# A change to a kernel

A Trainium2 kernel in raw Bass. Each change is traced through the code before it is run; then its result is given, and at the end why.

## The inputs

From the reference program:

~~~python
D_MODEL = 1024
BATCH = 1
SEQ = 512
DEPTH = 1
CHUNK = 64
EPS = 1e-6
A_HEADS = 8
A_KV_HEADS = 2
A_HEAD_DIM = 64
A_GROUP = A_HEADS // A_KV_HEADS
A_WINDOW = 128
A_WINDOW_CHUNKS = A_WINDOW // CHUNK
REL_BUCKETS = 32
REL_MAX_DIST = 128
B_HEADS = 4
B_KEY_DIM = 128
B_VAL_DIM = 128
B_CONV = 4
B_CONV_CH = 2 * B_HEADS * B_KEY_DIM + B_HEADS * B_VAL_DIM
MEM_LEN = 256
X_HEADS = 4
X_HEAD_DIM = 128
N_GROUPS = 4
EXPERTS_PER_GROUP = 8
N_EXPERTS = N_GROUPS * EXPERTS_PER_GROUP
TOP_K_IN_GROUP = 2
D_EXPERT = 256
IN_SIZES = (A_HEADS * A_HEAD_DIM, A_KV_HEADS * A_HEAD_DIM, A_KV_HEADS * A_HEAD_DIM,
            B_HEADS * B_KEY_DIM, B_HEADS * B_KEY_DIM, B_HEADS * B_VAL_DIM, B_HEADS * B_VAL_DIM,
            B_HEADS, B_HEADS, D_MODEL, D_MODEL)
IN_COLS = sum(IN_SIZES)
kernel_name = "hybrid_swa_gdn_hmoe_block"
~~~

The reference program's inputs, by name, type and shape:

~~~text
x: float32 [1, 512, 1024]
mem: float32 [1, 256, 1024]
rel_bias_table: float32 [32, 8]
norm_mix_g: float32 [1, 1024]
w_in: float32 [1, 1024, 4872]
a_sink: float32 [1, 8]
b_conv_w: float32 [1, 4, 1536]
b_A_log: float32 [1, 4]
b_dt_bias: float32 [1, 4]
b_norm_g: float32 [1, 128]
w_up_a: float32 [1, 512, 1024]
w_up_b: float32 [1, 512, 1024]
w_out: float32 [1, 1024, 1024]
norm_x_g: float32 [1, 1024]
norm_mem_g: float32 [1, 1024]
w_cq: float32 [1, 1024, 512]
w_ck: float32 [1, 1024, 512]
w_cv: float32 [1, 1024, 512]
w_co: float32 [1, 512, 1024]
norm_ffn_g: float32 [1, 1024]
w_group_router: float32 [1, 1024, 4]
b_group_router: float32 [1, 4]
w_expert_router: float32 [1, 1024, 32]
b_expert_router: float32 [1, 32]
w_exp_gate: float32 [1, 32, 1024, 256]
w_exp_up: float32 [1, 32, 1024, 256]
w_exp_down: float32 [1, 32, 256, 1024]
norm_final_g: float32 [1024]
~~~

## The kernel

This version passes the check below. Parts that the changes do not touch are left out, as marked.

~~~python
import itertools
from contextlib import ExitStack
import numpy as np
import concourse.bass as bass
from concourse import mybir
F32 = mybir.dt.float32
F32R = mybir.dt.float32r
I32 = mybir.dt.int32
ALU = mybir.AluOpType
ACT = mybir.ActivationFunctionType
AX = mybir.AxisListType.X
P = 128
# ... lines 13 to 20 left out
B_HEADS = 4
# ... lines 22 to 90 left out
def pieces_after(job):
    k = job[0]
    if k in ("kk", "tv") and job[1] % 2:
# ... lines 94 to 97 left out
def job_order():
# ... lines 99 to 109 left out
    jobs += [("ak",), ("av",)] + [("aq", j) for j in range(4)]
    def chunk_pair(a, b):
        out = []
        for kind in ("G", "kk", "tA", "qk", "tk", "tAT", "tv"):
# ... lines 114 to 119 left out
        for c in (a, b):
            out += [("u", c)] + [("o1", c)] * (c > 0) + [("S", c)] * (c < NT - 1) + [("o2", c)]
        return out
    delta = chunk_pair(0, 1) + chunk_pair(2, 3)
    pieces = [("gp", f, kk) if kk < KD - 1 else ("ga", f) for f in range(8) for kk in range(KD)]
    for job in delta:
# ... lines 126 to 131 left out
    pt = [[("pt", t, g) for g in range(4 if t else 2)] for t in range(NT)]
    jobs += sc[0] + [("gb", 0)] + sc[1] + [("gb", 1), ("gb", 2)] + pt[0] + sc[2] + [("gb", 3), ("pv", 0)]
    jobs += pt[1] + sc[3] + [("gb", 4)] + [("ty", c) for c in range(NT)] + [("pv", 1)] + pt[2] + [("gb", 5), ("pv", 2), ("gb", 6), ("gb", 7)]
    jobs += pt[3] + [("hT", "mem", t, q) for t in range(NM) for q in range(2)] + [("pv", 3)]
# ... lines 136 to 142 left out
    jobs += [("ck", 0, 0), turn[1][3], ("ck", 0, 1), ("ck", 1, 0), ("cq", 0), ("cq", 1), ("ck", 1, 1)] + [("xs", t, 0) for t in range(NT)]
    jobs += [("cq", 2), ("xp", 0, 0), ("xp", 1, 0), ("cq", 3), ("xw", 0), ("xw", 1)]
    jobs += [("xs", 0, 1), ("xs", 1, 1), ("xp", 2, 0), ("xp", 3, 0), ("xs", 2, 1), ("xw", 2), ("xw", 3), ("xp", 0, 1), ("xp", 1, 1), ("xv", 0)]
    jobs += [("xs", 3, 1), ("xp", 2, 1), ("xv", 1), ("co", 0, 0), ("xv", 2), ("co", 1, 0), ("xp", 3, 1), ("co", 0, 1), ("xv", 3)]
    turn = [[("hT", "ffn", t, q) for q in range(2)] for t in range(NT)]
    jobs += [turn[0][0], ("co", 1, 1), turn[0][1], turn[1][0], ("co", 2, 0), turn[1][1], ("rt", 0), ("co", 2, 1), ("rt", 1), ("pos", 0)]
    jobs += turn[2] + [("co", 3, 0), ("pos", 1), ("rt", 2), ("hT", "ffn", 3, 0), ("co", 3, 1), ("ra", 3), ("kr", 0), ("hT", "ffn", 3, 1), ("pos", 2), ("kr", 1), ("rt", 3)]
    jobs += [("g0", 0), ("g0", 1), ("pos", 3), ("g0", 2), ("g0", 3), ("ls",), ("gt",), ("most",)]
    return jobs
PARTIAL = ("gp", "wp", "g0", "ra", "xw")
# ... lines 153 to 159 stand in the diff
def split(job):
    return job[0] in ("conv", "z", "ak", "aq", "gp", "ga", "gb", "ua", "ub", "wp", "wo", "cq", "co")
def low_in_place(c):
    return c[0] in ("ua", "ub") or c == ("wo", 0) or (c[0] == "w_in" and (c[1] < C_BQ or c[1] >= C_GA))
def emptied_by(job):
    if job == ("g0", NT - 1):
        return "act"
    if job[0] in PARTIAL or job[0] == "kr":
        return None
    if job in COPIED_BY_DVE:
        return "dve"
    return "act" if job[0] in ON_ACT or job[:2] == ("hT", "ffn") else "dve"
def chunks_of(job):
# ... lines 173 to 177 left out
    if k == "aq":
        return [("w_in", C_AQ + 128 * (job[1] // 2))]
    if k in ("ak", "av"):
        return [("w_in", C_AK)]
    if k in ("gp", "ga"):
        return [("w_in", C_GA + 256 * (job[1] // 2))]
    if k == "gb":
# ... lines 185 to 193 left out
    if k == "cq":
        return [("cq", 256 * (job[1] // 2))]
# ... lines 196 to 198 left out
def program(nc, x, mem, rel_bias_table, norm_mix_g, w_in, a_sink, b_conv_w, b_A_log, b_dt_bias, b_norm_g,
# ... lines 200 to 206 left out
        for n, job in enumerate(j for j in jobs if emptied_by(j) == who):
            nth[job] = n + 1
    xmax_count, xsum_count, count = {}, {}, 0
    sums_after = {("xs", t, 0): [("xs", t - 1, 0)] * (t > 0) + [("xs", t, 0)] * (t == NT - 1) for t in range(NT)}
    sums_after |= {("xp", 2, 0): [("xs", 0, 1)], ("xs", 2, 1): [("xs", 1, 1), ("xs", 2, 1)], ("xs", 3, 1): [("xs", 3, 1)]}
    for job in jobs:
        if job[0] == "xs":
# ... lines 214 to 217 left out
    for job in jobs:
# ... lines 219 to 224 left out
    for job in jobs:
# ... lines 226 to 230 left out
    said = {("w_in", C_GB + 256): ("o2", NT - 1), ("ub", 0): ("cv", 0), ("cq", 0): ("wo", 1, 3), ("co", 512): ("xs", 3, 1)}
    for n in range(2, 7):
        said["w_in", C_BQ + 256 * n if n < 6 else C_BZ + 256] = ("conv", 2 * n - 3)
    for n, job in enumerate((("kk", 0), ("PX", 0, 1), ("kk", 2), ("PX", 2, 1))):
# ... lines 235 to 238 left out
    low_at = {("gb", 3) if job == ("gb", 2) else job: m for job, m in split_at.items()}
# ... lines 240 to 242 left out
    for n, job in enumerate(jobs):
        gates, routes = at["G", 0] <= n <= at["ga", 7], n >= at["ra", LAST_TILE]
        if job[0] in ("gp", "ga"):
# ... lines 246 to 252 left out
        elif job[0] in LATE_BANKS:
# ... lines 254 to 257 left out
        if job[0] in ("wp", "xw", "ra"):
            unfinished.add(bank_index[job])
        elif job[0] in ("wo", "xv") or job == ("rt", LAST_TILE):
# ... lines 261 to 267 left out
    with ExitStack() as ctx:
        def sb(name, shape, dt=F32):
            return ctx.enter_context(nc.sbuf_tensor(name, shape, dt))
        def sem(name):
            return ctx.enter_context(nc.semaphore(name))
        bank = ctx.enter_context(nc.psum_tensor("bank", [P, BANKS, 512], F32))
        xres = sb("xres", [P, NT, D])
# ... lines 275 to 306 left out
        zs = cut(NT * T, "p (i h d) -> p i h d", i=NT, h=B_HEADS)
# ... lines 308 to 311 left out
        av = cut(NT * P, "p (i t) -> p i t", i=NT)
        bias = rows[:, :, :].rearrange("p t d -> p (t d)")[:, 0:A_HEADS * A_KEYS].rearrange("p (h k) -> p h k", h=A_HEADS)
        o_flat = cut(2 * T)
        o_sb = [o_flat[:, T * c:T * c + T].rearrange("p (h l) -> p h l", h=B_HEADS) for c in range(2)]
# ... lines 316 to 318 left out
        work = {}
        work["a"] = work["w"] = cut(2 * T, "p (b h l) -> p b h l", b=2, h=B_HEADS)
        u_sb = cut(T, "p (h l) -> p h l", h=B_HEADS)
        state = cut(T, "p (h l) -> p h l", h=B_HEADS)
        xres_flat = xres[:, :, :].rearrange("p t d -> p (t d)")
        mem_rows = hT[:, 0:4, :].rearrange("p (m k) t -> p m (k t)", m=NM)
        for home, names in ((xres_flat, ("x", "at", "e", "bgk")),
                            (hT[:, :, :].rearrange("p k t -> p (k t)"), ("xt", "bv", "kd", "aqk"))):
            cut = cutter(home, KD * T)
            for name in names:
                work[name] = cut(2 * T, "p (b h l) -> p b h l", b=2, h=B_HEADS)
        work["p"] = work["e"]
        cut = cutter(rows[:, :, :].rearrange("p t d -> p (t d)"), 2 * D, A_HEADS * A_KEYS)
        diagonal, inverse, solved = cut(2 * TURN * B_HEADS), cut(P), cut(P, "p (k u r) -> p k u r", k=4, u=2)
        product = inverse.rearrange("p (k u r) -> p k u r", k=4, u=2)
        turned_rows = hT[:, :, :].rearrange("p k t -> p (k t)")[:, 0:2 * (32 * BLOCK + BLOCK)]
        o_sb += [work["bgk"][:, b] for b in range(2)]
# ... lines 336 to 339 left out
        ss_rows = [akT, av[:, :, :].rearrange("p i t -> p (i t)")]
# ... lines 341 to 368 left out
        a_log, dt_b = cut(B_HEADS), cut(B_HEADS)
# ... lines 370 to 376 left out
        rk16, neg_a, o_scale, one, neg_half = cut(16), cut(B_HEADS), cut(16), cut(1), cut(1)
# ... lines 378 to 390 left out
        before = cut(160, "p (t e) -> p t e", t=NT + 1)
# ... lines 392 to 414 left out
        def over_heads(m):
            return m.rearrange("p (o l) -> p o l", o=1).to_broadcast([P, B_HEADS, P])
        def per_head(s, c, n=P):
            return s[:, 4 * c:4 * c + 4].rearrange("p (h o) -> p h o", o=1).to_broadcast([P, B_HEADS, n])
# ... lines 419 to 429 left out
        done = sem("done")
# ... lines 431 to 442 left out
        silu_ready, sq_ready = sem("silu_ready"), sem("sq_ready")
        zth_ready, z_ready, zs_ready = sem("zth_ready"), sem("z_ready"), sem("zs_ready")
        ab_ready, ab_exp = sem("ab_ready"), sem("ab_exp")
        g_ready = sem("g_ready")
        cum_ready, cum_exp = sem("cum_ready"), sem("cum_exp")
        coef_ready = sem("coef_ready")
        diff_ready, dec_exp, dec_ready = sem("diff_ready"), sem("dec_exp"), sem("dec_ready")
# ... lines 450 to 456 stand in the diff
        merged_ready = sem("merged_ready")
        res_ready = sem("res_ready")
        grp_ready, grp_exp = sem("grp_ready"), sem("grp_exp")
        before_ready = sem("before_ready")
        oh_ready, slots_ready = sem("oh_ready"), sem("slots_ready")
        listed, list_ready, idx_ready = sem("listed"), sem("list_ready"), sem("idx_ready")
        w_rt_ready, ffn_rstd, dest_ready = sem("w_rt_ready"), sem("ffn_rstd"), sem("dest_ready")
# ... lines 464 to 480 left out
        step = {k: sem("step_" + k) for k in ("act", "dve", "pool")}
        def steps(eng, own):
# ... lines 483 to 486 left out
            def mark(ins, s=own):
                ins.then_inc(s, 1)
                count(s)
            def after(ins, s=own):
                ins.then_inc(s, 1)
                eng.wait_ge(s, count(s))
            def tell(s):
                eng.sem_inc(s, 1)
                count(s)
            return after, mark, tell, counted
        def job_done(eng, job):
            eng.wait_ge(done, at[job] + 1)
# ... lines 499 to 502 left out
        def chunk_free(eng, c):
            if c in part_of and not low_in_place(c):
                eng.wait_ge(w_lo, part_of[c] + 1)
            else:
                job_done(eng, last_use[c])
        def parts_free(eng, m):
            if before_part(m):
                job_done(eng, last_use[before_part(m)])
# ... lines 511 to 528 left out
        def half_bank(o, n):
            return o[:, 0:B_HEADS * P // 2].rearrange("p (h m b) -> p h m b", h=B_HEADS, b=LEVELS[n])
# ... lines 531 to 540 left out
        HALF = P // 2
# ... lines 542 to 551 left out
        small = [
            (cst[:, P:K_SLOT], consts[:, P:K_SLOT]), (rt[:, RT_SLOT:RT_SLOT + CAP + 2 * NT + 1], consts[:, K_SLOT:K_ALL]), (table[0:BUCKETS, :], rel_bias_table),
            (sink, everywhere(a_sink, A_HEADS)), (a_log, everywhere(b_A_log, B_HEADS)),
            (dt_b, everywhere(b_dt_bias, B_HEADS)), (gain_b, everywhere(b_norm_g, P)),
# ... lines 556 to 583 left out
        def chunk_source(c, lo):
# ... lines 585 to 590 left out
            w, width = {"w_in": (w_in, 256), "ub": (w_up_b, 512), "ck": (w_ck, 256),
                        "cv": (w_cv, 256), "cq": (w_cq, 256), "co": (w_co, 512)}[kind]
# ... lines 593 to 604 left out
        def _(sp):
# ... lines 606 to 612 left out
            for n, c in enumerate(chunks):
# ... lines 614 to 618 left out
                for v, j in itertools.product(range(2), range(2)) if interleaved(c) else []:
                    dst = chunk(c).rearrange("p (k j v c) -> p k j v c", j=2, v=2, c=HALF)[:, :, j, v, :]
                    src = w_in[0, :, c[1] + 256 * v + HALF * j:c[1] + 256 * v + HALF * j + HALF].rearrange("(k p) c -> p k c", p=P)
                    sp.dma_start(dst, src).then_inc(chunk_in[n % RING], 16)
                for lo in (0, HALF) if not interleaved(c) else []:
                    dst, src = chunk(c)[lo:lo + HALF, :].rearrange("p (k c) -> p k c", k=4 if c[0] in ("ua", "ub", "wo", "co") else 8), chunk_source(c, lo)
                    if n == 0:
                        dst, src = dst[:, 4:KD], src[:, 4:KD]
                    sp.dma_start(dst, src).then_inc(chunk_in[n % RING], 16)
                if n == RING - 1:
                    for dst, src in small:
                        sp.dma_start(dst, src).then_inc(small_in, 16)
                if n == RING + 1:
                    for dst, src in late:
                        sp.dma_start(dst, src).then_inc(late_in, 16)
                if n == place[("w_in", C_GB + 768)]:
                    job_done(sp, ("o2", NT - 1))
                    sp.dma_start(mem_rows, mem[0].rearrange("(t p) d -> p t d", p=P)).then_inc(mem_in, 16)
                if n == place[("ub", 512)]:
                    job_done(sp, ("pt", NT - 1, 3))
                    for t in range(NT):
                        sp.dma_start(xres[:, t, :], x[0, t * P:(t + 1) * P, :]).then_inc(x_in[t], 16)
                if n == place[("cq", 0)]:
# ... lines 642 to 644 left out
                if n == place[("co", 0)]:
                    job_done(sp, ("ck", 1, 1))
                    for i in range(3):
                        load_part(1, i)
            job_done(sp, ("cq", X_HEADS - 1))
# ... lines 650 to 654 left out
            job_done(sp, ("xs", NT - 1, 1))
            load_part(2, 0)
            job_done(sp, ("xv", NT - 1))
            load_part(2, 1)
            job_done(sp, ("co", NT - 1, 1))
# ... lines 660 to 701 left out
        def _(pool):
            after, _, _, _ = steps(pool, step["pool"])
            after(pool.memset(w_ab[:, :, 8:32], 0.0), cleared)
            after(pool.memset(neg_half, -0.5))
            def low_part(m):
# ... lines 707 to 711 left out
                for kk in range(0, KD, 2):
                    low, full, high = [by_row(tile)[:, kk:kk + 2, split_columns(c)] for tile in (low_of_chunk(c), chunk(c), high_of_chunk(c).bitcast(F32))]
                    after(pool.tensor_tensor(low, full, high, ALU.subtract), w_lo if kk == KD - 2 else step["pool"])
# ... lines 715 to 718 left out
            def totals(c):
                pool.wait_ge(oh_ready, 2 * c + 2)
                after(pool.tensor_tensor(before[:, c + 1, :], before[:, c, :], oh[2][:, c, :], ALU.add), before_ready)
                for j in range(2):
                    after(pool.tensor_scalar(dest_of[j][:, c, :], oh[j][:, c, :], dest_id[:, j * NT + c:j * NT + c + 1], None, ALU.mult), dest_ready if j else step["pool"])
            lead = chunk(split_chunks[0])
            pool.wait_ge(diag_ready, NT)
            for n in range(4):
                s = slice(n * CHUNK_W // 4, (n + 1) * CHUNK_W // 4)
                pool.wait_ge((lead_hi, w_hi)[n // 2], 1)
                after(pool.tensor_tensor(w_low[:, 0, s], lead[:, s], w_high[:, 0, s].bitcast(F32), ALU.subtract), w_lo if n == 3 else step["pool"])
            for t in range(NT):
                low_of_hT("mix", t)
            job_done(pool, ("hT", "mix", NT - 1, 1))
            for job in jobs:
# ... lines 734 to 749 left out
                for c in {("conv", 1): (0, 1), ("z", 1, 0): (0,), ("z", 1, 1): (1,)}.get(job, ()):
# ... lines 751 to 754 left out
                    for t in range(2):
                        after(pool.tensor_tensor(z[:, t], z[:, t], gains, ALU.mult), zs_ready if t else step["pool"])
                if job == ("aq", 0):
                    job_done(pool, ("ak",))
                    after(pool.memset(pt_prev[0:HALF, :, :], 0.0), cleared)
                if k == "G":
                    b = c % 2
                    pool.wait_ge(dec_exp, c + 1)
                    if c >= 2:
                        job_done(pool, ("tAT", c - 2))
# ... lines 765 to 770 stand in the diff
                    pr, over = prob[t][:, 2 * hp:2 * hp + 2], xstat[:, 16 * t + 12 + 2 * hp:16 * t + 14 + 2 * hp]
                    after(pool.tensor_tensor(pr, pr, over.rearrange("p (h o) -> p h o", o=1).to_broadcast([P, 2, MEM]), ALU.mult), xprob_ready)
                if k == "co" and c == 1:
                    n = 10 + job[1]
                    v, y, y2 = var[:, n:n + 1], rstd[:, n:n + 1], newton[:, n:n + 1]
                    if job[1] == LAST_TILE:
                        pool.wait_ge(squared, n + 1)
# ... lines 778 to 801 left out
            job_done(pool, ("g0", NT - 2))
# ... lines 803 to 884 left out
        def _(pe):
# ... lines 886 to 907 left out
            def emit(job):
                k, o = job[0], bank_of(job)
                oh4 = o.rearrange("p (h l) -> p h l", h=4)
# ... lines 911 to 924 left out
                if k == "hT":
                    _, phase, t, q = job
                    if phase in ("ffn", "x"):
                        job_empty(pe, ("co", t, q) if phase == "ffn" else ("wo", q, t))
                        for j in range(4):
                            ins = pe.transpose(oh4[:, j], xres[:, t, (4 * q + j) * P:(4 * q + j + 1) * P], ident)
                        return ins
                    elif phase == "mix":
                        pe.wait_ge(diag_ready, t + 1)
                        for j in range(4):
                            ins = sums(oh4[:, j], [(xres[:, t, (4 * q + j) * P:(4 * q + j + 1) * P], diag[:, t])])
                        return ins
                    pe.wait_ge(rows_ready, t + 1)
                    for j in range(4):
                        ins = pe.transpose(oh4[:, j], mem_rows[:, t, (4 * q + j) * P:(4 * q + j + 1) * P], ident)
# ... lines 940 to 1304 left out
        def _(act):
            after, _, tell, _ = steps(act, step["act"])
            def copy(o, i, s, scale=1.0):
                after(nc.scalar.activation(o, i, ACT.Copy, scale=scale), s)
            for dst, src in first:
                act.dma_start(dst, src).then_inc(first_in, 16)
            def high_part(m):
# ... lines 1312 to 1314 left out
                copy(*(by_row(tile)[:, :, split_columns(c)] for tile in (high_of_chunk(c), chunk(c))), w_hi)
            def high_of_hT(phase, t):
                if phase == "x":
                    job_done(act, ("wo", 1, t))
                for q in range(2):
                    job_empty(act, ("hT", phase, t, q))
                    copy(h_hi[:, 4 * q:4 * q + 4, t * P:(t + 1) * P], hT[:, 4 * q:4 * q + 4, t * P:(t + 1) * P], h_hi_ready[phase])
            def norm_rows(phase, tiles, source):
                base = NORM_TILES[phase]
                for t in range(tiles):
                    dst = rows[:, t % 2, :] if phase != "mem" else o_flat
                    if phase == "mix":
                        act.wait_ge(x_in[t], 16)
                    after(nc.scalar.activation(dst, source(t), ACT.Square, accum_out=squares[:, base + t:base + t + 1]), squared)
                if phase == "mix":
                    lead = chunk(split_chunks[0])
                    for half, (landed_on, n, ready) in enumerate(((lead_in, 16, lead_hi), (chunk_in[0], 32, w_hi))):
                        s = slice(half * CHUNK_W // 2, (half + 1) * CHUNK_W // 2)
                        act.wait_ge(landed_on, n)
                        copy(w_high[:, 0, s], lead[:, s], ready)
# ... lines 1335 to 1338 left out
                for t in range(tiles):
                    after(nc.scalar.activation(source(t), source(t), ACT.Copy, scale=rstd[:, base + t:base + t + 1]), rows_ready)
# ... lines 1341 to 1345 left out
            for n, job in enumerate(jobs):
                k, o = job[0], bank_of(job)
                oh4 = o.rearrange("p (h l) -> p h l", h=4)
# ... lines 1349 to 1352 left out
                if mine:
                    job_done(act, job)
                e = emptied["act"]
                if k == "o2":
                    act.wait_ge(o_raw, c + 1)
                    for h in range(B_HEADS):
                        n = 4 * c + h
                        after(nc.scalar.activation(oh4[:, h], o_sb[c][:, h], ACT.Square, accum_out=o_stat[:, n:n + 1]), e if h == 3 else step["act"])
# ... lines 1361 to 1374 left out
                if k == "conv":
# ... lines 1376 to 1378 left out
                    after(nc.scalar.activation(conv_th[:, c % 2, :], conv_y[:, c % 2, :], ACT.Tanh, scale=0.5), th_ready)
                    if 1 <= c <= 8:
                        i = c - 1
                        act.wait_ge(silu_ready, i + 1)
                        if i >= 6:
                            job_done(act, ("ss", 0))
                        after(nc.scalar.activation(conv_sq[i % 6], qkv[:, i, :], ACT.Square), sq_ready)
                if k == "ab":
# ... lines 1387 to 1391 left out
                    after(nc.scalar.activation(beta, beta, ACT.Tanh, scale=0.5), ab_exp)
                if k == "z":
                    job_done(act, job)
                    after(nc.scalar.activation(zs_of(job), o.rearrange("p (t c) -> p t c", t=2), ACT.Tanh, scale=0.5), zth_ready)
# ... lines 1396 to 1400 left out
                if k == "aq":
                    copy(aqT[:, c, :], o, e)
                if k == "ak":
                    copy(akT, o, e)
                if k == "av":
                    copy(av[:, :, :], oh4, e)
                if k in ("ga", "gb"):
                    if k == "ga" and c == 0:
                        act.wait_ge(silu_ready, 12)
                        job_done(act, ("ss", 1))
                    after(nc.scalar.activation((gate_a if k == "ga" else gate_b)[:, c, :], o, ACT.Tanh, scale=0.5), e)
# ... lines 1412 to 1419 left out
                if k == "pt":
                    g = c
                    if g < 2:
                        copy(pt_own[:, 4 * g:4 * g + 4, :], oh4, e)
                    else:
                        copy(pt_prev[HALF:P, 4 * (g - 2):4 * (g - 2) + 4, :], oh4[HALF:P], e)
                if k == "pv":
                    copy(yaT[:, :, c * P:(c + 1) * P], oh4, e)
                if k == "G":
                    act.wait_ge(diff_ready, c + 1)
                    after(nc.scalar.activation(work["e"][:, c % 2], work["e"][:, c % 2], ACT.Exp), dec_exp)
                if k == "tA":
                    act.wait_ge(a_ready, c + 1)
                    b = c % 2
                    by_column = diagonal.rearrange("p (m s) -> p s m", s=2 * B_HEADS)[:, B_HEADS * b:B_HEADS * b + B_HEADS]
# ... lines 1435 to 1440 stand in the diff
                    act.wait_ge(coef_ready, 1)
                    if c == 0:
                        act.wait_ge(zero_out, 16)
                    for name, s in (("bgk", s_bgk), ("kd", s_kd)):
                        for h in range(B_HEADS):
                            n = 4 * c + h
                            copy(work[name][:, c % 2, h], oh4[:, h], kside_ready if name == "kd" and h == 3 else step["act"], scale=s[:, n:n + 1])
                    tell(e)
                if k == "tv":
                    for h in range(B_HEADS):
                        n = 4 * c + h
                        copy(work["bv"][:, c % 2, h], oh4[:, h], v_ready if h == 3 else step["act"], scale=s_bv[:, n:n + 1])
                    tell(e)
                if k == "w":
                    copy(work["w"][:, c % 2], oh4, e, scale=-1.0)
                if k == "u":
                    copy(u_sb[:, :, :], oh4, e)
                if k == "ty":
                    copy(ybT[:, :, c * P:(c + 1) * P], oh4, e)
                if job in (("gb", 6), ("cv", 0)):
                    n, y, need = (0, yaT, ("pv", NT - 1)) if k == "cv" else (1, ybT, ("ty", NT - 1))
                    job_empty(act, need)
                    if n == 0:
                        job_done(act, ("hT", "mem", NM - 1, 1))
                    copy(y_hi[:, 4 * n:4 * n + 4, :], y, h_hi_ready["y"])
                if k == "ua":
                    act.wait_ge(merged_ready, c + 1)
                    copy(h_hi[:, c, :], gate_a[:, c, :], h_hi_ready["m"])
                if job == ("gb", 5):
# ... lines 1470 to 1478 left out
                if k == "cq":
                    copy(cqT[:, c, :], o, e, scale=float(P) ** -0.5)
                if k == "xs":
# ... lines 1482 to 1486 left out
                    for i in range(2):
                        h, so = 2 * hp + i, 16 * t
                        n = NORM_TILES["x"] + t
                        ins = nc.scalar.activation(prob[t][:, h, :], o[:, MEM * i:MEM * i + MEM], ACT.Exp, bias=xstat[:, so + 4 + h:so + 5 + h],
                                                   scale=rstd[:, n:n + 1], accum_out=xstat[:, so + 8 + h:so + 9 + h])
                        after(ins, e if i else step["act"])
                if k == "xp" and mine:
                    if job[1] >= 2:
                        job_done(act, ("xv", job[1] - 2))
                    copy(probT[job[1] % 2][:, 2 * c:2 * c + 2, :, :].rearrange("p h m t -> p (h m) t"), oh4, e)
                if k == "xv":
                    job_done(act, job)
                    copy(h_hi[:, 0:4, c * P:(c + 1) * P], oh4, h_hi_ready["ox"])
                if k == "co" and job[1] == LAST_TILE:
                    _, t, q = job
                    job_empty(act, job)
                    job_done(act, ("xv", t))
# ... lines 1504 to 1509 left out
                if job[:2] == ("hT", "ffn"):
                    _, _, t, q = job
                    copy(x_turned[t][:, 4 * q:4 * q + 4, :], oh4, e)
                    if (t, q) == (LAST_TILE, 1):
                        act.wait_ge(ffn_rstd, NT)
                        copy(normed_row[t], xres[:, t, :], hrow_ready, scale=rstd[:, 10 + t:11 + t])
                        act.dma_start(h_rows[t * P:(t + 1) * P, :], normed_row[t]).then_inc(last_hrow_out, 16)
                if k == "rt" and c < NT - 1:
                    act.wait_ge(ffn_rstd, c + 1)
                    job_done(act, job)
                    copy(x_row[c], xres[:, c, :], hrow_ready, scale=rstd[:, 10 + c:11 + c])
                if job == ("g0", NT - 1):
                    copy(first_rows, o, e)
# ... lines 1523 to 1528 left out
            def act_experts(i, count):
                for b in range(count):
                    e1, y = i * UNROLL + b + 1, b % DEEP
                    act.wait_ge(gu_done, e1)
                    nc.scalar.activation(gate_th, bank[:, 1, 0:P], ACT.Tanh, scale=0.5).then_inc(gth_ready, 1)
# ... lines 1534 to 1548 left out
            with act.If(most > CAP):
# ... lines 1550 to 1552 left out
                for r, e, n in rounds(act):
                    act.wait_ge(more_pe, n * 4 + 3)
                    nc.scalar.activation(gate_th, bank[:, 1, 0:P], ACT.Tanh, scale=0.5).then_inc(more_gth, 1)
# ... lines 1556 to 1565 left out
        def _(dve):
            after, mark, tell, counted = steps(dve, step["dve"])
            tt, ts, stt = nc.vector.tensor_tensor, nc.vector.tensor_scalar, nc.vector.scalar_tensor_tensor
            e = emptied["dve"]
            def rsqrt(o, v, n, s=None):
# ... lines 1571 to 1573 left out
                for i in range(3):
                    after(tt(tmp, o, o, ALU.mult))
                    after(stt(out=tmp, in0=tmp, scalar=-0.5, in1=v, op0=ALU.mult, op1=ALU.mult))
                    after(stt(out=o, in0=tmp, scalar=1.5, in1=o, op0=ALU.add, op1=ALU.mult), (s if i == 2 else None) or step["dve"])
# ... lines 1578 to 1595 left out
            def silu(i):
                dve.wait_ge(th_ready, i + 1)
                after(stt(out=qkv[:, i, :], in0=conv_th[:, i % 2, :], scalar=1.0, in1=conv_y[:, i % 2, :], op0=ALU.add, op1=ALU.mult), silu_ready)
# ... lines 1599 to 1606 left out
            def choose_experts(c):
# ... lines 1608 to 1612 left out
                after(stt(out=oh[2][:, c, :], in0=iota, scalar=sel_e[:, c, 1:2], in1=oh[0][:, c, :], op0=ALU.is_equal, op1=ALU.add), oh_ready)
                after(ts(oh[1][:, c, :], iota, sel_e[:, c, 1:2], None, ALU.is_equal), oh_ready)
            def invert_blocks(pair):
                after(nc.vector.tensor_copy(solved.rearrange("p k u r -> p (k u r)"), const(K_SEED)))
                dve.wait_ge(diagonal_ready, 2 * pair + 2)
                four_times = diagonal.rearrange("p (m o s) -> p m o s", o=1, s=2 * B_HEADS).to_broadcast([P, 2 * BLOCK, 4, 2 * B_HEADS])
                after(nc.vector.transpose(turned_rows[:, 0:4 * 256], four_times))
                own_block = turned_rows.rearrange("p (o u c) -> p o u c", o=1, u=2)
                for j in range(BLOCK - 1):
                    n = BLOCK - 1 - j
                    column = own_block[:, :, :, 33 * j + 1:33 * j + 1 + n].to_broadcast([P, 4, 2, n])
                    below, under = product[:, :, :, j + 1:BLOCK], solved[:, :, :, j + 1:BLOCK]
                    after(tt(below, column, solved[:, :, :, j:j + 1].to_broadcast([P, 4, 2, n]), ALU.mult))
                    after(tt(under, under, below, ALU.subtract))
                by_system = inverse.rearrange("p (s q k) -> p k q s", s=2 * B_HEADS, q=4)
                after(nc.vector.transpose(by_system, solved.rearrange("p k u r -> p (k u r)")))
                per_chunk = inverse.rearrange("p (b h o m) -> p b h o m", b=2, h=B_HEADS, o=1)
                own = cst[:, K_BLOCK:K_BLOCK + P // BLOCK].rearrange("p (o i n) -> p o i n", o=1, n=1).to_broadcast([P, B_HEADS, P // BLOCK, BLOCK])
                for b in range(2):
                    blocks = work["x"][:, b].rearrange("p h (i m) -> p h i m", m=BLOCK)
                    after(tt(blocks, per_chunk[:, b].to_broadcast([P, B_HEADS, P // BLOCK, BLOCK]), own, ALU.mult), x0_ready)
                for b in range(2):
                    after(nc.vector.transpose(work["xt"][:, b].rearrange("p h l -> p (h l)"), work["x"][:, b].rearrange("p h l -> p (h l)")))
            for job in jobs:
                k, o, c = job[0], bank_of(job), job[-1]
                oh4 = o.rearrange("p (h l) -> p h l", h=4)
# ... lines 1639 to 1644 left out
                if job == ("gb", 1):
                    job_empty(dve, ("o2", NT - 1))
# ... lines 1647 to 1652 left out
                if job in (("gb", 1), ("gb", 3)):
                    for ch, h in itertools.product((0, 1) if job[1] == 1 else (2, 3), range(B_HEADS)):
                        n = 4 * ch + h
                        ins = stt(out=zs[:, ch, h], in0=o_sb[ch][:, h], scalar=o_scale[:, n:n + 1], in1=zs[:, ch, h], op0=ALU.mult, op1=ALU.mult)
                        mark(ins) if h < 3 else after(ins, y_ready)
                if mine and k != "rt":
                    job_done(dve, job)
# ... lines 1660 to 1662 left out
                if k == "bias":
                    after(nc.vector.tensor_copy(bias_f[0:A_HEADS, :], o[0:A_HEADS, 0:BIAS_W]), biasf_ready)
                    tell(e)
                if k == "hT" and mine:
                    _, phase, t, q = job
                    dst = (memT if phase == "mem" else hT)[:, 4 * q:4 * q + 4, t * P:(t + 1) * P]
                    after(tt(dst, oh4, gcol[phase][:, 4 * q:4 * q + 4].rearrange("p (h o) -> p h o", o=1).to_broadcast([P, 4, P]), ALU.mult), e)
# ... lines 1670 to 1676 left out
                if k == "conv":
                    y = conv_y[:, c % 2, :]
                    after(ts(y, o, tap(c, 0), None, ALU.mult))
                    for s in range(1, 4):
                        ins = stt(out=y[:, s:T], in0=o[:, 0:T - s], scalar=tap(c, s), in1=y[:, s:T], op0=ALU.mult, op1=ALU.add)
# ... lines 1682 to 1685 left out
                    tell(e)
# ... lines 1687 to 1696 left out
                if k == "ab":
# ... lines 1698 to 1700 left out
                    dtb = dt_b.rearrange("p (o h) -> p o h", o=1).to_broadcast([P, NT, B_HEADS])
                    after(tt(v(g_tok), ab[:, :, 0:4], dtb, ALU.add))
                    after(ts(sp_m, g_tok, 0.0, None, ALU.max))
                    after(stt(out=sp_n, in0=sp_m, scalar=-2.0, in1=g_tok, op0=ALU.mult, op1=ALU.add))
                    after(nc.vector.tensor_copy(v(beta), ab[:, :, 4:8]), ab_ready)
                    tell(e)
                    dve.wait_ge(ab_exp, 1)
                    after(tt(sp_m, sp_m, sp_n, ALU.add))
                    na = neg_a.rearrange("p (o h) -> p o h", o=1).to_broadcast([P, NT, B_HEADS])
# ... lines 1710 to 1712 left out
                if k == "z":
                    dve.wait_ge(zth_ready, 2 * job[1] + c + 1)
                    z = zs_of(job)
                    after(stt(out=z, in0=z, scalar=1.0, in1=o.rearrange("p (t c) -> p t c", t=2), op0=ALU.add, op1=ALU.mult), z_ready)
                    tell(e)
                if k == "gcum":
# ... lines 1719 to 1721 left out
                    tell(e)
# ... lines 1723 to 1726 left out
                    after(nc.vector.tensor_copy(v(rk16), th(var[:, 16:32])))
                    after(ts(v(s_q), th(var[:, 0:16]), float(P) ** -0.5, None, ALU.mult))
                    dve.wait_ge(cum_exp, 3)
                    after(tt(s_bk, beta, rk16, ALU.mult))
                    after(tt(s_bgk, s_bk, gam, ALU.mult))
                    after(tt(s_kd, rk16, e_kd, ALU.mult))
                    after(ts(s_bv, beta, 0.5, None, ALU.mult), coef_ready)
                if k == "sc":
# ... lines 1735 to 1740 left out
                    after(stt(out=s[:, h0:h0 + 2, :], in0=o[:, 0:2 * n].rearrange("p (h k) -> p h k", h=2), scalar=float(A_DIM) ** -0.5,
# ... lines 1742 to 1746 left out
                        after(tt(stat[:, 0:8], stat[:, 0:8], sink, ALU.max))
                        after(ts(stat[:, 8:16], stat[:, 0:8], -1.0, None, ALU.mult))
                        after(tt(stat[:, 0:8], sink, stat[:, 0:8], ALU.subtract), sub_ready)
                if k == "G":
                    b = c % 2
                    dve.wait_ge(coef_ready, 1)
                    for h in range(B_HEADS):
# ... lines 1754 to 1776 stand in the diff
                        after(tt(work["p"][:, b], oh4, over_heads(const(K_LEVEL + job[2])), ALU.mult), e)
                    elif width == HALF:
                        w = columns(xt, job[2], True)[0:HALF]
                        after(tt(w, w, half_bank(o, job[2])[0:HALF], ALU.subtract), e)
                    else:
                        w = columns(xt, job[2], True)
                        after(tt(w, w, half_bank(o, job[2]), ALU.subtract))
                        if width < TURN:
                            after(nc.vector.transpose(x.rearrange("p h l -> p (h l)"), xt.rearrange("p h l -> p (h l)")), e)
                        else:
                            for lo in (0, HALF):
                                even, odd = slice(lo, lo + TURN), slice(lo + TURN, lo + HALF)
                                after(nc.vector.transpose(x[odd, :, even], xt[even, :, odd]), e if lo else step["dve"])
                if k == "o1":
                    after(tt(o_sb[c], oh4, per_head(gam, c), ALU.mult), o1_ready)
                    tell(e)
                if k == "o2":
                    job_done(dve, job)
                    if c == 0:
                        after(nc.vector.tensor_copy(o_sb[0], oh4), o_raw)
                    else:
                        after(tt(o_sb[c], o_sb[c], oh4, ALU.add), o_raw)
                if k == "S":
                    if c == 0:
                        after(nc.vector.tensor_copy(state[:, :, :], oh4), state_ready)
                    else:
                        after(tt(state[:, :, :], state[:, :, :], per_head(e_last, c), ALU.mult))
                        after(tt(state[:, :, :], state[:, :, :], oh4, ALU.add), state_ready)
                    tell(e)
                if k in ("ua", "ub"):
                    job_empty(dve, ("g" + k[1], c))
                    g = (gate_a if k == "ua" else gate_b)[:, c, :]
                    after(stt(out=g, in0=g, scalar=1.0, in1=o, op0=ALU.add, op1=ALU.mult), e)
# ... lines 1810 to 1816 left out
                if k == "wo":
# ... lines 1818 to 1820 left out
                    xs = xres[:, t, 512 * n:512 * n + 512]
                    after(stt(out=xs, in0=o, scalar=0.5, in1=xs, op0=ALU.mult, op1=ALU.add), e)
                if job in (("gb", 6), ("cv", 0)):
# ... lines 1824 to 1826 left out
                if job in COPIED_BY_DVE:
                    job_done(dve, ("xw", job[1] - 2))
                    after(nc.vector.tensor_copy(probT[job[1] % 2][:, 0:2, :, :].rearrange("p h m t -> p (h m) t"), oh4), e)
                if k == "xv":
                    dve.wait_ge(h_hi_ready["ox"], c + 1)
                    s = (slice(0, P), slice(0, 4), slice(c * P, (c + 1) * P))
                    after(tt(h_lo[s], oh4, h_hi[s].bitcast(F32), ALU.subtract), e)
# ... lines 1834 to 1840 left out
                if k == "gb" and c == 5:
                    rms(NORM_TILES["mem"], NM, rstd_ready)
                if k == "xs":
                    _, t, hp = job
                    job_done(dve, job)
# ... lines 1846 to 1852 left out
                if k == "co":
                    _, t, n = job
                    xs = xres[:, t, 512 * n:512 * n + 512]
                    after(tt(xs, xs, o, ALU.add), e)
                    if (t, n) == (LAST_TILE, 1):
                        choose_experts(t - 1)
                if k == "rt":
# ... lines 1860 to 1862 left out
                    job_done(dve, job)
                    r = rstd[:, 10 + c:11 + c]
                    after(stt(out=l_g[:, c, 0:GROUPS], in0=o[:, 0:GROUPS], scalar=r, in1=b_grp, op0=ALU.mult, op1=ALU.add))
                    after(stt(out=l_e[:, c, :], in0=o[:, GROUPS:36], scalar=r, in1=b_exp, op0=ALU.mult, op1=ALU.add))
                    tell(e)
# ... lines 1868 to 1872 left out
                    after(stt(out=le, in0=pen.rearrange("p (g o) -> p g o", o=1).to_broadcast([P, GROUPS, PER_GROUP]), scalar=BIG, in1=le, op0=ALU.mult, op1=ALU.add))
                    if c != LAST_TILE - 1:
                        choose_experts(c)
                if k == "pos":
                    after(ts(first_at[:, c, :], slot_iota, o[:, 0:1], oh[2][:, c, 0:1], ALU.is_equal, ALU.mult), first_slots)
                    for j in range(2):
                        after(stt(out=junk_e, in0=oh[j][:, c, :], scalar=1.0, in1=o[:, 0:EXPERTS], op0=ALU.mult, op1=ALU.mult, accum_out=pos_f[j][:, c:c + 1]))
                    tell(e)
                    for j in range(2):
                        after(ts(at_slot[j][:, c, :], slot_iota, pos_f[j][:, c:c + 1], None, ALU.is_equal), list_ready if j else step["dve"])
                if k == "gt":
                    by_half = lambda tile: tile.rearrange("p (h j) s -> p h j s", h=2)
                    after(tt(by_half(xgT[:, 0, :, :]), o.rearrange("p (j h s) -> p h j s", j=4, h=2), by_half(first_gain_slots), ALU.mult), turned_sb)
                    tell(e)
                if k == "ls":
                    after(ts(junk_e[0:CAP, :], o[0:CAP, 0:EXPERTS], float(T - PAD), -float(T), ALU.is_ge, ALU.mult))
                    after(stt(out=idx_all[0:CAP, :], in0=o[0:CAP, 0:EXPERTS], scalar=float(PAD), in1=junk_e[0:CAP, :], op0=ALU.add, op1=ALU.add), idx_ready)
                    after(ts(y_all, o[:, 0:EXPERTS], 2.0, half_id, ALU.mult, ALU.add), idx_ready)
                    tell(e)
                if k == "most":
# ... lines 1893 to 1897 left out
                    for j in range(2):
                        after(stt(out=slot_f[j], in0=pos_f[j], scalar=float(EXPERTS), in1=sel_e[:, :, j], op0=ALU.mult, op1=ALU.add))
# ... lines 1900 to 1902 left out
                    tell(e)
# ... lines 1904 to 1919 left out
            def dve_experts(i, count):
                for b in range(count):
# ... lines 1922 to 1928 left out
                    nc.vector.scalar_tensor_tensor(out=gated, in0=gate_th, scalar=1.0, in1=bank[:, 1, 0:P], op0=ALU.add, op1=ALU.mult).then_inc(step["dve"], 1)
                    dve.wait_ge(step["dve"], e1 + counted[step["dve"].name])
# ... lines 1931 to 1937 left out
            counted[step["dve"].name] += EXPERTS
# ... lines 1939 to 1991 left out
~~~

## The check

Each version is built for the chip and then run in the instruction-level simulator with its race detector on. The run must end, and the outputs must be finite and agree with the reference within bounds. A version can fail by a data race, a semaphore race, a deadlock, NaN or inf, wrong values, a read of memory that it has not written, or a refusal by the build. The simulator fills memory that was never written with NaN and refuses most reads of bytes that still belong to an earlier tile. The race detector takes semaphore waits and drains, with what follows from them, as order. Queue order serves between TensorE's matmuls and transposes, except in the row-tile case below; on another engine it does not order a compute instruction's write after an earlier compute instruction's read, whatever the distance. It also counts as data races, when nothing orders them, two engines on one PSUM bank and 32-partition quadrant, reads included; two matmuls from different row tiles of one tiling mode into one bank and quadrant; and two Pool instructions in which different Q7 cores both read or both write the same 16 partitions, the cores being counted from each operand's start partition. A wait on an engine's compute instruction covers its earlier compute instructions. Most reads of SBUF or PSUM bytes last written under another tensor's name are refused, padding included.

## Change 1, to the kernel above

~~~diff
--- before.py
+++ after.py
@@ -153,7 +153,7 @@
 LATE_BANKS = {"g0": 0, "gt": 0, "ls": 3, "most": 4, "kr": 6}
 EXP_AT = {("sc", 0, 3): 0, ("sc", 1, 3): 1, ("sc", 3, 0): 2, ("pt", 2, 3): 3}
 SOFTMAX_AT = {("gb", 1): 0, ("sc", 2, 0): 1, ("sc", 3, 0): 2, ("gb", 5): 3}
-ON_ACT = {"o2", "tAT", "tk", "tv", "w", "u", "ty", "ga", "gb", "pt", "pv", "aq", "ak", "av", "cq", "xs", "xp"}
+ON_ACT = {"o2", "qk", "tAT", "tk", "tv", "w", "u", "ty", "ga", "gb", "pt", "pv", "aq", "ak", "av", "cq", "xs", "xp"}
 COPIED_BY_DVE = (("xp", 2, 0), ("xp", 3, 0))
 LAST_TILE = NT - 1
 X_POOL = 2
@@ -450,7 +450,7 @@
         ap_ready = sem("ap_ready")
         a_ready = sem("a_ready")
         diagonal_ready, x0_ready = sem("diagonal_ready"), sem("x0_ready")
-        aqk_ready, kside_ready, v_ready = sem("aqk_ready"), sem("kside_ready"), sem("v_ready")
+        scored, aqk_ready, kside_ready, v_ready = sem("scored"), sem("aqk_ready"), sem("kside_ready"), sem("v_ready")
         o1_ready, o_raw, y_ready, state_ready = sem("o1_ready"), sem("o_raw"), sem("y_ready"), sem("state_ready")
         sub_ready, p_exp, sum_ready, prob_ready = sem("sub_ready"), sem("p_exp"), sem("sum_ready"), sem("prob_ready")
         xmax_ready, xprob_ready = sem("xmax_ready"), sem("xprob_ready")
@@ -765,6 +765,10 @@
                     after(pool.tensor_tensor(work["a"][:, b], work["e"][:, b], over_heads(const(K_STRICT)), ALU.mult), dec_ready)
                     for own in range(2) if b else ():
                         after(pool.tensor_tensor(work["e"][:, own], work["e"][:, own], over_heads(const(K_INCL)), ALU.mult), dec_ready)
+                if k == "qk":
+                    pool.wait_ge(scored, c + 1)
+                    scores = work["aqk"][:, c % 2]
+                    after(pool.tensor_tensor(scores, scores, work["e"][:, c % 2], ALU.mult), aqk_ready)
                 if k == "xs":
                     _, t, hp = job
                     pool.wait_ge(xmax_ready, xsum_count[job])
@@ -1435,6 +1439,13 @@
                     for lo in range(0, P, TURN):
                         own = slice(lo, lo + TURN)
                         copy(by_column[own], work["a"][own, b, :, own], diagonal_ready if lo == P - TURN else step["act"])
+                if k == "qk":
+                    if c >= 2:
+                        job_done(act, ("o2", c - 2))
+                    for h in range(B_HEADS):
+                        n = 4 * c + h
+                        copy(work["aqk"][:, c % 2, h], oh4[:, h], scored if h == 3 else step["act"], scale=rk16[:, n:n + 1])
+                    tell(e)
                 if k == "tAT":
                     copy(work["at"][:, c % 2], oh4, e)
                 if k == "tk":
@@ -1754,23 +1765,25 @@
                         ins = ts(work["e"][:, b, h], oh4[:, h], g_cum[:, 4 * c + h:4 * c + h + 1], 0.0, ALU.subtract, ALU.min)
                         mark(ins) if h < 3 else after(ins, diff_ready)
                     tell(e)
-                if k in ("kk", "qk"):
-                    b, dst, dec = c % 2, *(("x", "a") if k == "kk" else ("aqk", "e"))
-                    dve.wait_ge(dec_ready, 4 * (c // 2) + b + (1 if k == "kk" else 3))
+                if k == "kk":
+                    b = c % 2
+                    dve.wait_ge(dec_ready, 4 * (c // 2) + b + 1)
                     for h in range(B_HEADS):
-                        ins = stt(out=work[dst][:, b, h], in0=oh4[:, h], scalar=rk16[:, 4 * c + h:4 * c + h + 1], in1=work[dec][:, b, h], op0=ALU.mult, op1=ALU.mult)
-                        mark(ins) if h < 3 else after(ins, ap_ready if k == "kk" else aqk_ready)
+                        ins = stt(out=work["x"][:, b, h], in0=oh4[:, h], scalar=rk16[:, 4 * c + h:4 * c + h + 1], in1=work["a"][:, b, h], op0=ALU.mult, op1=ALU.mult)
+                        mark(ins) if h < 3 else after(ins, ap_ready)
                     tell(e)
-                    if k == "qk" and b:
-                        invert_blocks(c // 2)
                 if k == "tA":
                     for h in range(B_HEADS):
                         ins = stt(out=work["a"][:, c % 2, h], in0=oh4[:, h], scalar=s_bk[:, 4 * c + h:4 * c + h + 1], in1=ident, op0=ALU.mult, op1=ALU.subtract)
                         mark(ins) if h < 3 else after(ins, a_ready)
                     tell(e)
+                    if c % 2:
+                        invert_blocks(c // 2)
                 if k in ("P", "PX"):
                     b, width = job[1] % 2, LEVELS[job[2]]
                     x, xt = work["x"][:, b], work["xt"][:, b]
+                    if job[::2] == ("P", 0):
+                        dve.wait_ge(aqk_ready, job[1] + 1)
                     if k == "P" and width == HALF:
                         after(nc.vector.tensor_copy(work["p"][HALF:P, b, :, 0:HALF], half_bank(o, job[2])[HALF:P, :, 0]), e)
                     elif k == "P":
~~~

### Trace

1. The diff in order.
 - `ON_ACT` gains `"qk"`, so the four qk banks are emptied by ScalarE.
 - A new semaphore `scored`.
 - Pool gains a qk branch: wait `scored`, multiply `work["aqk"][:, c % 2]` by `work["e"][:, c % 2]`, increment `aqk_ready`.
 - ScalarE gains a qk branch: PSUM times `rk16` into `work["aqk"]`, increment `scored`, `tell(e)`.
 - VectorE loses qk with its `dec_ready` wait. `invert_blocks` moves to odd tA, and P at level 0 waits for `aqk_ready`.

2. Accounting of emptied banks. `emptied_by(("qk", c))` now gives "act", and `nth` is computed from that function. In the ScalarE loop `mine` brings `job_done(act, job)`; the branch ends in exactly one `tell(e)`, after four copies that each waited for their own completion. VectorE no longer increments for qk. One increment on one queue per job keeps both counts consistent.

3. Is `rk16` written before ScalarE reads it? VectorE writes it in gcum, before `coef_ready`. The ScalarE qk branch does not wait for `coef_ready`, but the list has tA before qk, and ScalarE's tA branch runs `act.wait_ge(a_ready, c + 1)`. VectorE increments `a_ready` in tA, later than gcum, with self waits between. For c = 0, `a_ready` >= 1 already covers `rk16`. The operand is a [P, 1] fp32 column, legal as an ACTIVATE scale.

4. `scored` and `aqk_ready` by hand. Head 3 increments `scored`; heads 0 to 2 increment `step["act"]`. Values are 1, 2, 3, 4 for c = 0..3. Pool waits c + 1. Pool's `after` increments `aqk_ready` once per chunk, as VectorE did: its first three heads went through `mark` to the step semaphore. Each semaphore has one incrementing engine, so no foreign increment can meet a wait.

5. Is `e` final when Pool reads it? In G(1) Pool writes `a[1]`, then `e[0]`, `e[1]`, each with `after`. `dec_ready` goes 1 (G(0)), 2, 3, 4. Pool's qk(0) follows on the same engine, and those waits order it. This matters, because the race detector takes semaphore waits and drains, with what follows from them, as order, and queue order serves between TensorE's matmuls and transposes, not on Pool. Pool works in SBUF only here, as that engine must; the PSUM read is done by ScalarE.

6. Does anything overwrite `e` before Pool has read it? `work["p"] = work["e"]`, and VectorE writes p in P jobs. The new wait tests `job[::2] == ("P", 0)`: for ("P", 0, 0) the slice is ("P", 0), so it waits `aqk_ready` >= 1; for ("P", 1, 0) >= 2, ("P", 2, 0) >= 3, ("P", 3, 0) >= 4. The count for chunk c covers Pool's read of `e[c % 2]`. It also covers Pool's earlier incl writes, which the removed `dec_ready` wait used to cover. Higher levels come later on VectorE. The G(2) write of `e[0]` comes after P(0, 0), so it is covered too.

7. Reuse of `aqk`. At c = 2, ScalarE overwrites `aqk[0]`, last written by Pool and read by PE in o2(0). The branch runs `job_done(act, ("o2", 0))`; c = 3 uses o2(1). PE must have consumed Pool's result before o2, so Pool's c - 2 write lies behind that. At c = 0 the buffer overlays hT columns of k = 6, 7; `job_done` on qk(0) covers PE's earlier work, and the normalisation reads by ScalarE waited for themselves. Pool's reads for h_lo lie behind the PE jobs that used h_lo.

8. `zero_out` is waited by ScalarE only in tk(0), after qk(0). Does that DMA read the `aqk` bytes? Its source lines are left out. The old VectorE qk branch held no such wait, while tk guards bgk and kd. Nothing printed ties the DMA to aqk.

9. `invert_blocks` moved to tA(1) and tA(3). It overwrites `work["x"]` for both chunks. PE reads x in tA(0) and tA(1) to transpose; VectorE ran `job_done` on the odd tA, whose done value also covers tA(0). It writes `turned_rows` 0..1023, which is xt. BLOCK = 16 follows from `diagonal` of 256 = 2·16·8; the declared width is 1056, reaching 32 columns into bv. Reads end at 528 + 33·14 + 1 = 991, so bv is neither written nor read through it. For tA(3), readers of xt from chunks 0 and 1 precede in the job list and done covers them.

10. Can that move deadlock? VectorE waits `diagonal_ready` >= 2 after raising `a_ready` to 2 and emptying tA(1). ScalarE's tA(1) needs `a_ready` >= 2 and jobs earlier in the list. It raises `diagonal_ready` before its qk branch. For pair 1 the values are 4 and 4. P(0, 0) waits on Pool's qk(0), which waits on ScalarE's qk(0), which waits on PE's qk(0): all earlier list positions, so the chain closes.

11. Does any consumer of `a` lose order? Pool at G(2) rewrites `a[0]`, read by ScalarE in tA(0). Pool waits `dec_exp` >= 3, which ScalarE raises after tA(0), and tAT(0) done. VectorE's kk keeps thresholds 1, 2, 5, 6 from `4 * (c // 2) + b + 1`.

12. Does PE find xt complete, now written earlier? The final transposes precede every VectorE P job in program order, with `after` on each. PE's own wait lines are left out, but those writes have only moved earlier against P and PX. The product is (score · rk16) · e with the same order of factors, so the values hold.

13. Weighing. The riskiest new access is VectorE's write of `work["p"]` over the `work["e"]` bytes that Pool still reads. It is closed by `dve.wait_ge(aqk_ready, job[1] + 1)`. The early overwrite of x is closed by the odd tA `job_done`. What remains is the unseen `zero_out` source and PE waits that might have leaned on VectorE's old `aqk_ready`. The printed lines favour a pass.

Verdict before the run: it passes the check (chance of passing: 85 in 100).

### Result

The version passed the check. It also gave the right result on a Trainium2 chip.

## Why change 1 passed

A near version failed with a data race:

~~~text
RaceCondition: Single-core race (core 0)
WRITE(xres) without proper synchronization with prior op READ(xres) which is Pool instruction #80, but this WRITE is only synchronized with Pool instructions through #79.
Prior Instruction I-673 :  PL TensorTensor wait:S[scored]>=1 out=[dt.float32@hT_set+3072:[[4096, 128], [1, 512]]] in=[dt.float32@hT_set+3072:[[4096, 128], [1, 512]], dt.float32@xres_set+2048:[[4096, 128], [1, 512]]] op=AluOpType.mult  update:S[aqk_ready]++1
[cut]
~~~

From that version to this one:

~~~diff
--- before.py
+++ after.py
@@ -1783,4 +1783,6 @@
                     b, width = job[1] % 2, LEVELS[job[2]]
                     x, xt = work["x"][:, b], work["xt"][:, b]
+                    if job[::2] == ("P", 0):
+                        dve.wait_ge(aqk_ready, job[1] + 1)
                     if k == "P" and width == HALF:
                         after(nc.vector.tensor_copy(work["p"][HALF:P, b, :, 0:HALF], half_bank(o, job[2])[HALF:P, :, 0]), e)
~~~

The riskiest place is the shared buffer set up by `work["p"] = work["e"]`. After the change Pool reads `work["e"][:, c % 2]` in its qk branch, while VectorE writes `work["p"]` in the P jobs. VectorE no longer does the qk product itself, so its own earlier progress says nothing about that read.

The closing line is `dve.wait_ge(aqk_ready, job[1] + 1)`. Pool increments `aqk_ready` when its multiply completes, so P at level 0 for chunks 0 to 3 waits for counts 1 to 4. Later levels follow on VectorE.

The near version lacks exactly that wait and its `if`. Its message names the Pool multiply I-673, Pool instruction #80, with `wait:S[scored]>=1`, hence chunk 0. Its inputs are hT_set+3072 (`aqk`, the fourth 1024-wide name) and xres_set+2048 (`e`, the third). The later xres write is ordered only through #79. The printed part of the message does not name the writing instruction. The only lines that differ add a wait to VectorE's P branch at level 0, so the unordered write is VectorE's, in ("P", 0, 0) or later.

The rule is the check's: a write and another engine's access to the same bytes need order from semaphore waits or drains, with what follows from them. The skill's architecture page likewise says engines run in parallel and synchronise only through semaphores.

The moved `invert_blocks` stays behind `job_done` on the odd tA, which covers the earlier reads of x by PE.

The trace in hindsight. Step 6 decided it: it found the alias of `p` on `e` and matched the wait to Pool's count for each chunk. Its counts 1 to 4 recompute correctly, as do the `dec_ready` values in step 5, the thresholds 1, 2, 5, 6 in step 11, and the width 1056 and last read 991 in step 9. BLOCK = 16 in step 9 rests on a diagonal of 256, whose TURN is in left-out lines. Step 7 (PE's use of `aqk` in o2), step 8 (the source of `zero_out`) and step 12 (PE's waits) also rest on left-out lines. The simulator pass settles those doubts for the checker; the separate correct chip run is evidence for that run only.

To carry over. When an elementwise product moves from one engine to another, check each buffer that it reads for aliases, and check that the next writer under the other name is ordered after the new reader's completion by semaphore waits or drains, with what follows from them, and, where it waits, with the count for each chunk.
